# A change to a kernel

A Trainium2 kernel in raw Bass. Each change is traced through the code before it is run; then its result is given, and at the end why.

## The inputs

From the reference program:

~~~python
D_MODEL = 1024
BATCH = 1
SEQ = 1024
DEPTH = 1
DEC_BATCH = 8
DEC_SEQ = 16
PAST_LEN = 128
CHUNK = 64
W_A = 512
CONV_A_WIDTH = 3
N_HEADS = 4
HEAD_K = 128
HEAD_V = 128
W_QK = N_HEADS * HEAD_K
W_VV = N_HEADS * HEAD_V
W_QKV = 2 * W_QK + W_VV
CONV_QKV_WIDTH = 4
D_FF = 4 * D_MODEL
IN_SIZES = (W_A, W_A, W_A, W_QKV, W_VV, N_HEADS, N_HEADS, D_MODEL, D_MODEL)
IN_WIDTH = 3 * W_A + W_QKV + W_VV + 2 * N_HEADS + 2 * D_MODEL
EPS = 1e-6
kernel_name = "hybrid_stream_gconv_gdn_step"
_drawn_inputs = setup_inputs
def setup_inputs(seed: int = 0) -> dict:
    key = jax.random.key(seed)
    ks = jax.random.split(key, 24)
    f32 = jnp.float32
    nrm = lambda k, s, sc: jax.random.normal(k, s, f32) * sc
    dt = jnp.exp(jax.random.uniform(ks[10], (DEPTH, N_HEADS), f32, np.log(1e-3), np.log(1e-1)))
    return {
        "x_prompt": nrm(ks[0], (BATCH, SEQ, D_MODEL), 1.0),
        "x_sample": nrm(ks[1], (DEC_BATCH, DEC_SEQ, D_MODEL), 1.0),
        "state_conv_a": nrm(ks[2], (DEPTH, DEC_BATCH, CONV_A_WIDTH - 1, W_A), 1.0),
        "state_conv_qkv": nrm(ks[3], (DEPTH, DEC_BATCH, CONV_QKV_WIDTH - 1, W_QKV), 1.0),
        "state_delta": nrm(ks[4], (DEPTH, DEC_BATCH, N_HEADS, HEAD_K, HEAD_V), HEAD_K ** -0.5),
        "norm1_g": 1.0 + nrm(ks[5], (DEPTH, D_MODEL), 0.02),
        "w_in": nrm(ks[6], (DEPTH, D_MODEL, IN_WIDTH), D_MODEL ** -0.5),
        "conv_a_w": nrm(ks[7], (DEPTH, CONV_A_WIDTH, W_A), CONV_A_WIDTH ** -0.5),
        "w_a_out": nrm(ks[8], (DEPTH, W_A, D_MODEL), W_A ** -0.5),
        "conv_qkv_w": nrm(ks[9], (DEPTH, CONV_QKV_WIDTH, W_QKV), CONV_QKV_WIDTH ** -0.5),
        "a_log": jnp.log(jax.random.uniform(ks[11], (DEPTH, N_HEADS), f32, 1.0, 16.0)),
        "dt_bias": dt + jnp.log(-jnp.expm1(-dt)),
        "onorm_g": 1.0 + nrm(ks[12], (DEPTH, HEAD_V), 0.02),
        "w_b_out": nrm(ks[13], (DEPTH, W_VV, D_MODEL), W_VV ** -0.5),
        "w_o": nrm(ks[14], (DEPTH, D_MODEL, D_MODEL), D_MODEL ** -0.5),
        "norm2_g": 1.0 + nrm(ks[15], (DEPTH, D_MODEL), 0.02),
        "w_up": nrm(ks[16], (DEPTH, D_MODEL, D_FF), D_MODEL ** -0.5),
        "w_down": nrm(ks[17], (DEPTH, D_FF, D_MODEL), D_FF ** -0.5),
        "final_g": 1.0 + nrm(ks[18], (D_MODEL,), 0.02),
    }
def setup_inputs(seed=0):
    import zlib
    import numpy as np
    out = dict(_drawn_inputs(seed))
    spreads = {}
    factors = {'onorm_g': 8.0, 'norm2_g': 3.423, 'final_g': 2.896}
    for name, (base, spread) in spreads.items():
        noise = np.random.default_rng([zlib.crc32(name.encode()), seed]).standard_normal(out[name].shape)
        drawn = base * np.exp(spread * noise) if base else spread * noise
        out[name] = __import__('jax').numpy.asarray(drawn.astype(out[name].dtype))
    for name, factor in factors.items():
        out[name] = (out[name] * factor).astype(out[name].dtype)
    return out
~~~

## The kernel

This version passes the check below. Parts that the changes do not touch are left out, as marked.

~~~python
from contextlib import ExitStack
import numpy as np
import concourse.bass as bass
from concourse import mybir
ACT = mybir.ActivationFunctionType
ALU = mybir.AluOpType
F32 = mybir.dt.float32
F32R = mybir.dt.float32r
P = 128
D = 1024
KD = D // P
ROWS_P, STREAMS, SLEN = 1024, 8, 16
ROWS = ROWS_P + STREAMS * SLEN
RT = ROWS // P
# ... lines 15 to 18 left out
H = 4
WQKV = 1536
TQ = WQKV // P
# ... lines 22 to 27 left out
EPS = 1e-6
LEVELS = 7
LEVELS_S = 4
NEG = -1.0e30
C_ID, C_ONE, C_INC, C_NEG, C_STR, C_BLK, C_LEV = 0, 128, 256, 512, 768, 1024, 1152
C_SEQ = C_LEV + LEVELS * P
C_SEL = C_SEQ + STREAMS
C_END = C_SEL + 2 * H
# ... lines 36 to 42 left out
    same = (i // SLEN) == (j // SLEN)
    for n, block in enumerate((np.ones((P, P), bool), same)):
# ... lines 45 to 69 left out
def build(nc, x_prompt, x_sample, state_conv_a, state_conv_qkv, state_delta, norm1_g, w_in, conv_a_w,
          w_a_out, conv_qkv_w, a_log, dt_bias, onorm_g, w_b_out, w_o, norm2_g, w_up, w_down, final_g,
          table, y_prompt, y_sample, p_conv_a, p_conv_qkv, p_delta, s_conv_a, s_conv_qkv, s_delta):
    mem = Memory(nc)
    n_names = [0]
    def at(name, shape, dt, offset):
        n_names[0] += 1
        return nc.alloc_sbuf_tensor_at(f"{name}_{n_names[0]}", shape, dt, offset=offset)
    with ExitStack() as stack:
        ps = stack.enter_context(nc.psum_tensor("ps", [P, 8, 512], F32))
# ... lines 80 to 85 left out
        con = keep("con", C_END)
        vec = keep("vec", V_END)
        ba = keep("ba", RT, 2 * H)
        stat = keep("stat", 4, RT)
        half = keep("half", 80)
        hist_q = keep("hist_q", TQ, STREAMS * 3)
        hist_a = keep("hist_a", TA, STREAMS * 2)
        xn_hi = at("xn_hi", [P, KD, ROWS], F32R, mem.xn)
        xn_lo = at("xn_lo", [P, KD, ROWS], F32R, mem.xn + KD * ROWS * 4)
        rows = at("rows", [P, RT, D], F32, mem.h)
        qkv = at("qkv", [P, 3 * H, ROWS], F32, mem.q)
        ident = con[:, C_ID:C_ID + P]
        ones = con[:, C_ONE:C_ONE + P]
# ... lines 99 to 108 stand in the diff
        b.branch_a(w_in)
        b.states_out(3, TA, p_conv_a, s_conv_a)
        b.merge("a", w_in, w_a_out)
        b.recycle()
        b.close(w_o, x_prompt, x_sample, norm2_g, w_up, w_down, final_g, y_prompt, y_sample)
class Builder:
    def __init__(self, nc, stack, ps, at, mem, con, vec, ba, stat, half, hist_q, hist_a, xn_hi, xn_lo,
                 rows, qkv, ident, ones):
        self.nc, self.stack, self.ps, self.at, self.mem = nc, stack, ps, at, mem
        self.con, self.vec, self.ba, self.stat, self.half = con, vec, ba, stat, half
        self.hist_q, self.hist_a, self.xn_hi, self.xn_lo = hist_q, hist_a, xn_hi, xn_lo
        self.rows, self.qkv, self.ident, self.ones = rows, qkv, ident, ones
        self.n_sems, self.live = 0, []
    def sems(self, *names):
        self.n_sems += 1
        made = [self.nc.alloc_semaphore(name=f"{n}_{self.n_sems}") for n in names]
        self.live += made
        return made
    def recycle(self):
        self.nc.clear_and_free_semaphores(self.live)
        self.live = []
        self.nc.all_engine_barrier()
    def three(self, s):
        return self.ps[:, 3 * s:3 * s + 3, 0:NW]
    def product(self, out_set, k_tiles, w_hi, w_lo, x_hi, x_lo):
        nc = self.nc
        for g in range(NT):
            rows = slice(g * NW, (g + 1) * NW)
            for k in range(k_tiles):
                for n, (w, x) in enumerate(((w_hi, x_hi), (w_hi, x_lo), (w_lo, x_hi))):
                    last = nc.tensor.matmul(self.ps[:, 3 * out_set + g, 0:NW], w(k), x[:, k, rows],
# ... lines 140 to 146 stand in the diff
        t, q, h = self.mem.t, self.mem.q, self.mem.h
        raw, hi, lo = self.ring(2, t, t + 8192)
        tile_at = lambda f: q + f * ROWS * 4
# ... lines 150 to 152 left out
        gain = self.at("gain1", [P, D], F32, tile_at(8))
        scaled = [self.at("scaled0", [P, D], F32, tile_at(8) + 4096), self.at("scaled1", [P, D], F32, tile_at(8) + 8192)]
        junk = self.at("junk", [P, D], F32, tile_at(8) + 12288)
        w8 = self.at("w8", [P, KD, 2 * H], F32, tile_at(6))
        w8_hi = self.at("w8_hi", [P, KD, 2 * H], F32R, tile_at(6) + 256)
        w8_pad = self.at("w8_pad", [P, KD, P], F32R, tile_at(7))
        ba_rows = self.at("ba_rows", [4 * H, ROWS], F32, tile_at(5))
        vrow = self.at("vrow", [V_END, P], F32, tile_at(2))
# ... lines 161 to 168 stand in the diff
        v_turned, v_moved, w8_cleared, w8_split, ba_done, ba_moved, ba_turned, ba_out = self.sems(
            "v_turned", "v_moved", "w8_cleared", "w8_split", "ba_done", "ba_moved", "ba_turned", "ba_out")
        hi_done, lo_done, unit_done, pre_done, cleared, conv, tanh_done, out_done = self.sems(
            "hi_done", "lo_done", "unit_done", "pre_done", "cleared", "conv", "tanh_done", "out_done")
# ... lines 173 to 188 left out
        with nc.Block() as block:
            @block.sync
            def _(sp):
# ... lines 192 to 203 left out
                sp.dma_start(gain[:, :], norm1_g.to_broadcast([P, D])).then_inc(gain_in, 16)
                sp.dma_start(self.con[:, 0:C_INC], table[:, 0:C_INC]).then_inc(ident_in, 16)
# ... lines 206 to 212 left out
                for col, src in ((V_G1, norm1_g.rearrange("l (f p) -> (l f) p", p=P)),
# ... lines 214 to 216 left out
                                 (V_ON, onorm_g)):
                    sp.dma_start(vrow[col:col + src.shape[0], :], src).then_inc(loaded, 16)
# ... lines 219 to 224 stand in the diff
            def _(act):
                def square(r):
                    act.wait_ge(x_in[group_of[r]], 16)
                    if r:
                        act.wait_ge(squared, r)
                    nc.scalar.activation(junk[:, :], self.rows[:, r, :], ACT.Square,
                                         accum_out=stat[:, 0, r:r + 1]).then_inc(squared, 1)
# ... lines 232 to 256 left out
                def squash(tile):
                    act.wait_ge(conv, STEPS * tile + 5)
# ... lines 259 to 264 stand in the diff
                rounded(0)
                square(2)
                split(1)
                rounded(1)
                square(3)
# ... lines 270 to 294 left out
                nc.scalar.copy(ba_rows[:, 2 * NW:ROWS], ps[0:4 * H, 6, 0:NW]).then_inc(ba_moved, 1)
                squash(0)
                squash(1)
                for tile in range(2, TQ):
                    if tile + 1 < TQ:
                        split(tile + 1)
# ... lines 301 to 306 stand in the diff
                nc.gpsimd.memset(pre[1][:, 0:3], 0.0).then_inc(cleared, 1)
                nc.gpsimd.memset(w8_pad[:, :, :].bitcast(F32), 0.0).then_inc(w8_cleared, 1)
                pool.wait_ge(half_set, 2)
                for r in range(RT):
# ... lines 311 to 316 stand in the diff
                    dve.wait_ge(squared, r + 1)
                    nc.vector.tensor_scalar(stat[:, 1, r:r + 1], stat[:, 0, r:r + 1], 1.0 / D, EPS,
                                            ALU.mult, ALU.add).then_inc(mean, 1)
                def scale(r):
# ... lines 321 to 325 left out
                    nc.vector.scalar_tensor_tensor(scaled[r % 2][:, :], self.rows[:, r, :], stat[:, 2, r:r + 1],
                                                   gain[:, :], ALU.mult, ALU.mult).then_inc(scaled_ok, 1)
                def left(r):
                    for x in range(2):
                        dve.wait_ge(n_hi, 2 * r + x + 1)
                        at = (slice(None), slice(4 * x, 4 * x + 4), slice(r * P, (r + 1) * P))
                        nc.vector.tensor_tensor(self.xn_lo[at], ps[:, t_bank(r) + x, :].rearrange("p (k c) -> p k c", c=P),
                                                self.xn_hi[at].bitcast(F32), ALU.subtract).then_inc(n_lo, 1)
# ... lines 334 to 336 left out
                def convolve(tile, between):
# ... lines 338 to 343 left out
                    if tile:
                        dve.wait_ge(out_done, 2 * tile)
# ... lines 346 to 350 left out
                    tail = self.tail[:, tile, :]
# ... lines 352 to 358 left out
                    nc.vector.scalar_tensor_tensor(out[:, 0:ROWS_P], th[:, 0:ROWS_P], 1.0,
                                                   acc[:, 0:ROWS_P], ALU.add, ALU.mult).then_inc(out_done, 1)
                    nc.vector.scalar_tensor_tensor(
                        out[:, ROWS_P:ROWS].rearrange("p (s t) -> p s t", t=SLEN),
                        streams(th)[:, :, 0:SLEN], 1.0, streams(acc)[:, :, 0:SLEN],
                        ALU.add, ALU.mult).then_inc(out_done, 1)
                nc.vector.memset(self.half[:, 0:44], -0.5).then_inc(half_set, 1)
                nc.vector.memset(self.half[:, 44:80], 0.5).then_inc(half_set, 1)
# ... lines 367 to 384 left out
                nc.vector.tensor_tensor(w8_pad[:, :, 2 * H:4 * H], w8[:, :, :], w8_hi[:, :, :].bitcast(F32),
                                        ALU.subtract).then_inc(w8_split, 1)
                dve.wait_ge(v_moved, 2)
                rest(2)
                convolve(0, None)
                convolve(1, 3)
# ... lines 391 to 398 stand in the diff
                    pe.wait_ge(scaled_ok, r + 1)
                    if r >= 2:
                        pe.wait_ge(n_lo, 2 * r - 2)
                    for k in range(KD):
                        last = nc.tensor.transpose(ps[:, t_bank(r) + k // 4, k % 4 * P:(k % 4 + 1) * P],
                                                   scaled[r % 2][:, k * P:(k + 1) * P], self.ident)
                    last.then_inc(turned, 1)
                def unit(tile, g, ks=range(KD)):
# ... lines 407 to 414 left out
                    for k in ks:
                        x_at, w = slice(g * NW, (g + 1) * NW), slice(k * P, (k + 1) * P)
                        for m, (y, x) in enumerate(((hi, self.xn_hi), (hi, self.xn_lo), (lo, self.xn_hi))):
                            last = nc.tensor.matmul(ps[:, bank(tile, g), 0:NW], y[:, s, w], x[:, k, x_at],
# ... lines 419 to 424 stand in the diff
                r = 3
                for g in range(2):
                    for tile in range(2):
                        unit(tile, g, range(4))
                        if r < RT:
                            turn(r)
# ... lines 431 to 435 left out
                pe.wait_ge(loaded, 16 * 8)
# ... lines 437 to 455 left out
                for tile in range(2, TQ):
                    for g in range(NT):
                        unit(tile, g)
                    if tile == 2:
                        pe.wait_ge(ba_moved, 2)
                        for r in range(RT):
# ... lines 462 to 467 stand in the diff
        lo = self.at("w_lo", [P, slots, 1024], F32R, split_at + slots * 4096)
        return raw, hi, lo
    def round_hi(self, raw, hi, slot, hi_done):
        self.nc.scalar.copy(hi[:, slot, :], raw[:, slot, :]).then_inc(hi_done, 1)
    def take_lo(self, raw, hi, lo, slot, lo_done):
        self.nc.vector.tensor_tensor(lo[:, slot, :], raw[:, slot, :], hi[:, slot, :].bitcast(F32),
                                     ALU.subtract).then_inc(lo_done, 1)
    def states_out(self, width, tiles, prompt_out, sample_out):
        nc, ps = self.nc, self.ps
        n = width - 1
        m = n * (1 + STREAMS)
        back = self.at("state_rows", [m, tiles * P], F32, self.mem.t)
        turned, copied, stored = self.sems("turned", "copied", "stored")
        per = 4
        with nc.Block() as block:
            @block.tensor
            def _(pe):
                for f in range(tiles):
                    last = nc.tensor.transpose(ps[0:m, f // per, f % per * P:(f % per + 1) * P],
                                               self.tail[:, f, 0:m], self.ident)
                last.then_inc(turned, 1)
            @block.vector
            def _(dve):
                dve.wait_ge(turned, 1)
                nc.vector.tensor_copy(back[:, :].rearrange("p (b c) -> p b c", c=per * P),
                                      ps[0:m, 0:tiles // per, 0:per * P]).then_inc(copied, 1)
            @block.sync
            def _(sp):
                sp.wait_ge(copied, 1)
# ... lines 497 to 615 stand in the diff
        signals = ("ngc", "sg", "gb", "kk", "pq", "ktr", "vtr", "dif", "dec", "egb", "kks", "fm", "ft", "pt", "kt", "vp",
# ... lines 617 to 622 stand in the diff
        part = lambda which, n: qkv[:, which * H:(which + 1) * H, n * P:(n + 1) * P]
        kind = lambda n: int(n == SAMPLE)
        last_level = lambda n: (LEVELS_S if n == SAMPLE else LEVELS) - 1
        idb = con[:, None, C_ID:C_ID + P].to_broadcast([P, H, P])
        per_row = lambda name, n: v[name][:, n, :, None].to_broadcast([P, H, P])
        table = lambda col, n: con[:, None, col + kind(n) * P:col + (kind(n) + 1) * P].to_broadcast([P, H, P])
# ... lines 629 to 635 left out
        def of(n):
            return lanes[n % 2], sem[n % 2], n // 2, 4 * (n % 2)
# ... lines 638 to 643 stand in the diff
                sp.dma_start(p_delta[0, 0].rearrange("h k v -> k h v"), state[:, :, :]).then_inc(stored, 16)
                for h in range(H):
                    sp.wait_ge(s_out, 2 * h + 2)
                    sp.dma_start(s_delta[0, :, h].rearrange("s k v -> k s v"), s_all[:, h, :, :]).then_inc(stored, 16)
                sp.wait_ge(stored, 16 * (H + 1))
            @block.gpsimd
            def _(pool):
                mul = lambda out, x, y: nc.gpsimd.tensor_tensor(out, x, y, ALU.mult)
                def tables(n):
                    b, s, c, _ = of(n)
# ... lines 654 to 659 left out
                    mul(b["ft"][:, :, :], table(C_STR, n), per_row("sigma", n)).then_inc(s["sg"], 1)
                def decayed(n):
                    b, s, c, _ = of(n)
# ... lines 663 to 670 left out
                def rooted(n):
                    b, s, c, _ = of(n)
                    pool.wait_ge(s["osq"], c + 1)
# ... lines 674 to 698 left out
            def _(act):
# ... lines 700 to 717 left out
                def squares(n):
                    b, s, c, z = of(n)
                    act.wait_ge(s["o"], c + 1)
                    if n:
                        act.wait_ge(sem[(n - 1) % 2]["sq"], H * ((n - 1) // 2 + 1))
                    for h in range(H):
                        nc.scalar.activation(junk[:, h, :], bank(z + 1)[:, h, :], ACT.Square,
                                             accum_out=v["osum"][:, n, h:h + 1]).then_inc(s["sq"], 1)
# ... lines 726 to 758 left out
            def _(dve):
# ... lines 760 to 818 left out
                def mean(n):
                    b, s, c, z = of(n)
                    dve.wait_ge(s["sq"], H * (c + 1))
                    nc.vector.scalar_tensor_tensor(v["osq"][:, n, :], v["osum"][:, n, :], 1.0 / P, v["q_eps"][:, n, :],
                                                   ALU.mult, ALU.add).then_inc(s["osq"], 1)
# ... lines 824 to 826 left out
                    tensor(b["on"][:, :, :], bank(z + 1), per_row("f", n), ALU.mult).then_inc(s["on"], 1)
                def spread(h):
                    ww = lanes[SAMPLE % 2]["ww"]
                    tensor(qkv[:, H + h, 0:STREAMS * P].rearrange("p (s c) -> p s c", c=P),
                           ww[:, h, None, :].to_broadcast([P, STREAMS, P]),
                           con[:, C_SEQ:C_SEL, None].to_broadcast([P, STREAMS, P]), ALU.mult).then_inc(wx_done, 1)
# ... lines 833 to 845 left out
                for period in PERIODS:
# ... lines 847 to 852 left out
                        factors(B)
                    if valid(A):
# ... lines 855 to 860 stand in the diff
                    if valid(A):
                        masked(A, 6)
# ... lines 863 to 892 left out
            def _(pe):
                mm, turn = nc.tensor.matmul, nc.tensor.transpose
# ... lines 895 to 964 left out
                def state_rows(n):
# ... lines 966 to 1023 left out
                for period in PERIODS:
# ... lines 1025 to 1029 left out
                    if valid(B):
                        key_products(B)
                    if valid(A):
# ... lines 1033 to 1038 stand in the diff
                        level_begin(A, 5)
                    if valid(B):
                        level_zero(B)
# ... lines 1042 to 1076 left out
    def gate_o(self, w_in):
        nc, ps = self.nc, self.ps
# ... lines 1079 to 1089 left out
        with nc.Block() as block:
            @block.sync
            def _(sp):
                for u in range(H):
                    if u >= 2:
                        sp.wait_ge(lo_done, u - 1)
                    sp.dma_start(raw[:, u % 2, :].rearrange("p (k c) -> p k c", c=P),
                                 cols[:, :, COL_Z + u * P:COL_Z + (u + 1) * P]).then_inc(raw_ready[u % 2], 16)
            @block.scalar
            def _(act):
                for u in range(H + 1):
                    if u < H:
                        act.wait_ge(raw_ready[u % 2], 16 * (u // 2) + 16)
                        if u >= 2:
                            act.wait_ge(projected, u - 1)
                        self.round_hi(raw, hi, u % 2, hi_done)
                    if u:
                        f = u - 1
                        act.wait_ge(projected, f + 1)
                        if f:
                            act.wait_ge(silu, f)
                        nc.scalar.activation(wide(th[:, :]), self.three(f % 2), ACT.Tanh, scale=0.5).then_inc(tanh_done, 1)
                        act.wait_ge(z_free, f + 1)
                        nc.scalar.activation(self.y_hi[:, f, :], gated[:, :], ACT.Copy, scale=0.5).then_inc(y_hi_done, 1)
            @block.vector
            def _(dve):
# ... lines 1116 to 1134 left out
            def _(pe):
                for u in range(H):
                    pe.wait_ge(lo_done, u + 1)
                    if u >= 2:
                        pe.wait_ge(silu, u - 1)
                    self.product(u % 2, KD, lambda k: hi[:, u % 2, k * P:(k + 1) * P],
                                 lambda k: lo[:, u % 2, k * P:(k + 1) * P], self.xn_hi, self.xn_lo
                                 ).then_inc(projected, 1)
    def merge(self, branch, w_in, w_out):
        nc, ps = self.nc, self.ps
# ... lines 1145 to 1151 left out
        prod = self.at("gated_y", [P, ROWS], F32, self.mem.t + 24576)
# ... lines 1153 to 1164 left out
        with nc.Block() as block:
            @block.sync
            def _(sp):
                def loads(i):
                    for s in (0, 2, 1):
                        if later(i):
                            sp.wait_ge(lo_done[s], i)
                        if s < 2:
                            dst = raw[:, s, :].rearrange("p (k c) -> p k c", c=P)
                            src = cols[:, :, bass.ds(i * (2 * P) + (col + s * P), P)]
                        else:
                            dst = raw[:, s, :].rearrange("p (k c) -> p k c", c=2 * P)
                            src = outs[:, :, bass.ds(i * (2 * P), 2 * P)]
                        sp.dma_start(dst, src).then_inc(raw_ready[s], 16)
                for i in range(N):
                    loads(i)
            @block.scalar
            def _(act):
# ... lines 1183 to 1206 left out
            def _(dve):
# ... lines 1208 to 1235 left out
            def _(pe):
# ... lines 1237 to 1253 left out
    def branch_a(self, w_in):
        nc, ps = self.nc, self.ps
# ... lines 1256 to 1263 left out
        self.tail = self.at("tail_a", [P, TA, 18], F32, self.mem.v + 2 * 4736 + 4608)
# ... lines 1265 to 1284 left out
        with nc.Block() as block:
            @block.sync
            def _(sp):
                for u in range(U):
                    if u >= 2:
                        sp.wait_ge(lo_done, u - 1)
                    c = COLS[u % 3] + u // 3 * P
                    sp.dma_start(raw[:, u % 2, :].rearrange("p (k c) -> p k c", c=P),
                                 cols[:, :, c:c + P]).then_inc(raw_ready[u % 2], 16)
            @block.scalar
            def _(act):
# ... lines 1296 to 1313 left out
            def _(dve):
# ... lines 1315 to 1349 left out
            def _(pe):
                for u in range(U):
                    pe.wait_ge(lo_done, u + 1)
                    if u >= 2:
                        f, kind = (u - 2) // 3, (u - 2) % 3
                        pe.wait_ge((c_out, u_in, out)[kind], (f + 1, 3 * f + 3, 3 * f + 3)[kind])
                    self.product(u % 2, KD, lambda k: hi[:, u % 2, k * P:(k + 1) * P],
                                 lambda k: lo[:, u % 2, k * P:(k + 1) * P], self.xn_hi, self.xn_lo
                                 ).then_inc(projected, 1)
    def close(self, w_o, x_prompt, x_sample, norm2_g, w_up, w_down, final_g, y_prompt, y_sample):
        nc, ps, stat = self.nc, self.ps, self.stat
# ... lines 1361 to 1377 left out
        junk = self.at("junk", [P, D], F32, raw_at + 12288)
        assert raw_at + 4 * 4096 + ROWS * 4 <= self.mem.h, (raw_at + 4 * 4096 + ROWS * 4, self.mem.h)
        x_first, x_in = self.sems("x_first", "x_in")
        gain_in, mix_hi, mix_lo, wo_done, added, squared, mean, rooted, scaled_ok = self.sems(
# ... lines 1382 to 1384 left out
        hi_done, lo_done, up_done, relu_done, relu_sq, a_hi_done, a_lo_done, down_done, summed = self.sems(
# ... lines 1386 to 1389 left out
        up = w_up[0].rearrange("(k p) c -> p k c", p=P)
# ... lines 1391 to 1500 left out
            def _(pool):
                for r in range(RT):
                    pool.wait_ge(mean, r + 1)
                    nc.gpsimd.tensor_tensor(stat[:, 2, r:r + 1], stat[:, 1, r:r + 1], self.half[:, 0:1],
                                            ALU.pow).then_inc(rooted, 1)
                for r in range(RT):
                    pool.wait_ge(f_mean, r + 1)
                    nc.gpsimd.tensor_tensor(stat[:, 2, r:r + 1], stat[:, 1, r:r + 1], self.half[:, 0:1],
                                            ALU.pow).then_inc(f_rooted, 1)
# ... lines 1510 to 1611 left out
                def turn(r):
                    pe.wait_ge(scaled_ok, r + 1)
                    if r >= 2:
                        pe.wait_ge(n_lo, 2 * r - 2)
                    for k in range(KD):
                        last = nc.tensor.transpose(ps[:, t_bank(r) + k // 4, k % 4 * P:(k % 4 + 1) * P],
                                                   scaled[:, k * P:(k + 1) * P], self.ident)
                    last.then_inc(turned, 1)
# ... lines 1620 to 1722 left out
~~~

## The check

Each version is built for the chip and then run in the instruction-level simulator with its race detector on. The run must end, and the outputs must be finite and agree with the reference within bounds. A version can fail by a data race, a semaphore race, a deadlock, NaN or inf, wrong values, a read of memory that it has not written, or a refusal by the build. The simulator fills memory that was never written with NaN and refuses most reads of bytes that still belong to an earlier tile.

## Change 1, to the kernel above

~~~diff
--- before.py
+++ after.py
@@ -99,10 +99,8 @@
         b = Builder(nc, stack, ps, at, mem, con, vec, ba, stat, half, hist_q, hist_a, xn_hi, xn_lo,
                     rows, qkv, ident, ones)
         b.front(table, norm1_g, norm2_g, conv_qkv_w, conv_a_w, onorm_g, state_conv_qkv, state_conv_a,
-                x_prompt, x_sample, w_in)
-        b.states_out(4, TQ, p_conv_qkv, s_conv_qkv)
-        b.recycle()
-        b.delta(a_log, dt_bias, state_delta, p_delta, s_delta)
+                x_prompt, x_sample, w_in, a_log, dt_bias)
+        b.delta(state_delta, p_delta, s_delta, p_conv_qkv, s_conv_qkv)
         b.recycle()
         b.gate_o(w_in)
         b.merge("b", w_in, w_b_out)
@@ -140,7 +138,7 @@
                                             start=(k == 0 and n == 0), stop=(k == k_tiles - 1 and n == 2))
         return last
     def front(self, table, norm1_g, norm2_g, conv_qkv_w, conv_a_w, onorm_g, state_conv_qkv, state_conv_a,
-              x_prompt, x_sample, w_in):
+              x_prompt, x_sample, w_in, a_log, dt_bias):
         nc, ps, stat = self.nc, self.ps, self.stat
         L, S0 = padded(4)
         A = L - 3
@@ -161,8 +159,12 @@
         qrow = self.at("qrow", [STREAMS * 3, WQKV], F32, tile_at(2) + 512)
         arow = self.at("arow", [STREAMS * 2, WA], F32, tile_at(2) + 512 + 6144)
         self.tail = self.at("tail_q", [P, TQ, 27], F32, h + 20000)
+        square_of = [self.at(f"square{n}", [P, ROWS], F32, h + 9472 + n * ROWS * 4) for n in range(2)]
+        v, alog, dtb, ea, gseq, egls = self.gate_tables()
         x_in = self.sems(*(f"x_in{n}" for n in range(5)))
         raw_ready = self.sems("raw_ready0", "raw_ready1")
+        gates_in, k_squared, summed, gate_act, gate_dve, gate_pe, root_done = self.sems(
+            "gates_in", "k_squared", "summed", "gate_act", "gate_dve", "gate_pe", "root_done")
         ident_in, gain_in, loaded, w8_in, half_set = self.sems("ident_in", "gain_in", "loaded", "w8_in", "half_set")
         squared, mean, rooted, scaled_ok, turned, n_hi, n_lo = self.sems(
             "squared", "mean", "rooted", "scaled_ok", "turned", "n_hi", "n_lo")
@@ -219,6 +221,8 @@
                 sp.dma_start(qrow[:, :], state_conv_qkv.rearrange("l s t c -> (l s t) c")).then_inc(loaded, 16)
                 sp.dma_start(arow[:, :], state_conv_a.rearrange("l s t c -> (l s t) c")).then_inc(loaded, 16)
                 sp.dma_start(self.con[:, C_INC:C_END], table[:, C_INC:C_END]).then_inc(loaded, 16)
+                sp.dma_start(alog[:, :], a_log.to_broadcast([P, H])).then_inc(gates_in, 16)
+                sp.dma_start(dtb[:, :], dt_bias.to_broadcast([P, H])).then_inc(gates_in, 16)
                 for tile in range(2, TQ):
                     load(tile)
             @block.scalar
@@ -259,6 +263,11 @@
                     if tile:
                         act.wait_ge(out_done, 2 * tile)
                     nc.scalar.activation(th[:, 0:A], acc[:, 0:A], ACT.Tanh, scale=0.5).then_inc(tanh_done, 1)
+                def squares(f):
+                    act.wait_ge(out_done, 2 * f + 2)
+                    if f >= 2:
+                        act.wait_ge(summed, f - 1)
+                    nc.scalar.activation(square_of[f % 2][:, :], self.qkv[:, f, :], ACT.Square).then_inc(k_squared, 1)
                 square(0)
                 square(1)
                 split(0)
@@ -301,6 +310,25 @@
                     for g in range(NT):
                         evacuate(tile, g)
                     squash(tile)
+                    if 1 <= tile <= 2 * H:
+                        squares(tile - 1)
+                    if tile == 2:
+                        squares(0)
+                    if tile == 3:
+                        act.wait_ge(gates_in, 32)
+                        nc.scalar.activation(ea[:, :], alog[:, :], ACT.Exp).then_inc(gate_act, 1)
+                        act.wait_ge(ba_out, 1)
+                        nc.scalar.activation(v["tb"][:, :, :], self.ba[:, :, 0:H], ACT.Tanh, scale=0.5).then_inc(gate_act, 1)
+                        act.wait_ge(gate_dve, 3)
+                        nc.scalar.activation(v["y"][:, :, :], v["ax"][:, :, :], ACT.Exp, scale=-1.0).then_inc(gate_act, 1)
+                    if tile == 9:
+                        act.wait_ge(gate_dve, 22)
+                        nc.scalar.activation(v["eg"][:, :, :], v["gc"][:, :, :], ACT.Exp).then_inc(gate_act, 1)
+                        nc.scalar.activation(v["ekt"][:, :, :], v["glc"][:, :, :], ACT.Exp).then_inc(gate_act, 1)
+                        nc.scalar.activation(v["egl"][:, :, :], ps[:, 6, 64:64 + RT * H].rearrange("p (r c) -> p r c", c=H),
+                                             ACT.Exp).then_inc(gate_act, 1)
+                        nc.scalar.activation(egls[:, :, :], ps[:, 6, 128:128 + STREAMS * H].rearrange("p (r c) -> p r c", c=H),
+                                             ACT.Exp).then_inc(gate_act, 1)
             @block.gpsimd
             def _(pool):
                 nc.gpsimd.memset(pre[0][:, 0:3], 0.0).then_inc(cleared, 1)
@@ -311,6 +339,10 @@
                     pool.wait_ge(mean, r + 1)
                     nc.gpsimd.tensor_tensor(stat[:, 2, r:r + 1], stat[:, 1, r:r + 1], self.half[:, 0:1],
                                             ALU.pow).then_inc(rooted, 1)
+                pool.wait_ge(gate_dve, 24)
+                nc.gpsimd.tensor_tensor(v["root"][:, :, :], v["k_eps"][:, :, :],
+                                        self.half[:, 44:80].rearrange("p (r c) -> p r c", c=H),
+                                        ALU.pow).then_inc(root_done, 1)
             @block.vector
             def _(dve):
                 def mean_of(r):
@@ -391,8 +423,52 @@
                 dve.wait_ge(ba_turned, 1)
                 nc.vector.tensor_copy(self.ba[:, :, :],
                                       ps[:, 4, 0:RT * 2 * H].rearrange("p (r c) -> p r c", c=2 * H)).then_inc(ba_out, 1)
+                vv, tt_, ts_, stt = nc.vector, nc.vector.tensor_tensor, nc.vector.tensor_scalar, nc.vector.scalar_tensor_tensor
+                al = {k: a[:, :, :] for k, a in v.items()}
+                n = [0]
+                def step(ins):
+                    n[0] += 1
+                    ins.then_inc(gate_dve, 1)
+                    dve.wait_ge(gate_dve, n[0])
                 for tile in range(2, TQ):
                     convolve(tile, tile + 2 if tile + 2 < TQ else None)
+                    if tile == 2:
+                        dve.wait_ge(gates_in, 32)
+                        dve.wait_ge(ba_out, 1)
+                        step(tt_(al["xa"], self.ba[:, :, H:2 * H], dtb[:, None, :].to_broadcast([P, RT, H]), ALU.add))
+                        step(ts_(al["sp"], al["xa"], -1.0, None, ALU.mult))
+                        step(tt_(al["ax"], al["xa"], al["sp"], ALU.max))
+                    if tile == 4:
+                        dve.wait_ge(gate_act, 3)
+                        step(ts_(al["den"], al["y"], 2.0, None, ALU.add))
+                        step(vv.reciprocal(al["rec"], al["den"]))
+                        step(tt_(al["sr"], al["y"], al["rec"], ALU.mult))
+                        step(tt_(al["s2"], al["sr"], al["sr"], ALU.mult))
+                        step(ts_(al["poly"], al["s2"], 1.0 / 17, None, ALU.mult))
+                        for k in (15, 13, 11, 9, 7, 5, 3):
+                            step(stt(al["poly"], al["poly"], 1.0 / k, al["s2"], ALU.add, ALU.mult))
+                        step(stt(al["sp"], al["poly"], 1.0, al["sr"], ALU.add, ALU.mult))
+                        step(ts_(al["xa"], al["xa"], 0.0, -0.5, ALU.max, ALU.mult))
+                        step(tt_(al["sp"], al["xa"], al["sp"], ALU.subtract))
+                        step(stt(al["g"], al["sp"], 2.0, ea[:, None, :].to_broadcast([P, RT, H]), ALU.mult, ALU.mult))
+                        assert n[0] == 19, n
+                        step(tt_(gseq[:, :, :], self.con[:, C_SEQ:C_SEL, None].to_broadcast([P, STREAMS, H]),
+                                 v["g"][:, RT - 1, None, :].to_broadcast([P, STREAMS, H]), ALU.mult))
+                    if tile == 8:
+                        dve.wait_ge(gate_pe, 1)
+                        step(vv.tensor_copy(al["gc"], ps[:, 6, 0:RT * H].rearrange("p (r c) -> p r c", c=H)))
+                        step(tt_(al["glc"], ps[:, 6, 64:64 + RT * H].rearrange("p (r c) -> p r c", c=H), al["gc"],
+                                 ALU.subtract))
+                        step(ts_(al["beta"], al["tb"], 0.5, 0.5, ALU.mult, ALU.add))
+                    if tile == 10:
+                        dve.wait_ge(summed, 2 * H)
+                        sums = ps[:, 5, 0:2 * H * RT].rearrange("p (h r) -> p r h", r=RT)
+                        step(ts_(al["k_eps"], sums[:, :, H:2 * H], 4 * EPS, None, ALU.add))
+                        step(ts_(al["q_eps"], sums[:, :, 0:H], 4 * EPS, P * EPS, ALU.add, ALU.mult))
+                        step(vv.reciprocal(al["rk2"], al["k_eps"]))
+                        step(tt_(al["sigma"], al["beta"], al["rk2"], ALU.mult))
+                dve.wait_ge(root_done, 1)
+                step(ts_(al["vr"], al["root"], 0.5, None, ALU.mult))
             @block.tensor
             def _(pe):
                 def turn(r):
@@ -419,6 +495,12 @@
                                                     start=(k == 0 and m == 0), stop=(k == KD - 1 and m == 2))
                     if ks[-1] == KD - 1:
                         last.then_inc(unit_done, 1)
+                def sums(f):
+                    pe.wait_ge(k_squared, f + 1)
+                    for r in range(RT):
+                        last = nc.tensor.matmul(ps[:, 5, f * RT + r:f * RT + r + 1], square_of[f % 2][:, r * P:(r + 1) * P],
+                                                self.con[:, C_ONE:C_ONE + 1], start=True, stop=True)
+                    last.then_inc(summed, 1)
                 pe.wait_ge(ident_in, 16)
                 for r in range(3):
                     turn(r)
@@ -462,6 +544,34 @@
                             last = nc.tensor.matmul(ps[:, 4, r * 2 * H:(r + 1) * 2 * H], ba_rows[:, r * P:(r + 1) * P],
                                                     self.con[0:4 * H, C_SEL:C_SEL + 2 * H], start=True, stop=True)
                         last.then_inc(ba_turned, 1)
+                    if 3 <= tile < 3 + 2 * H:
+                        sums(tile - 3)
+                    if tile == 7:
+                        pe.wait_ge(gate_dve, 20)
+                        mm, con = nc.tensor.matmul, self.con
+                        gp = v["g"][:, 0:RT - 1, :].rearrange("p r c -> p (r c)")
+                        gs = v["g"][:, RT - 1, :]
+                        a, b = H * (RT - 1), H * RT
+                        mm(ps[:, 6, 0:a], con[:, C_INC:C_INC + P], gp, start=True, stop=True)
+                        mm(ps[:, 6, a:b], con[:, C_INC + P:C_INC + 2 * P], gs, start=True, stop=True)
+                        mm(ps[:, 6, 64:64 + a], self.ones, gp, start=True, stop=True)
+                        mm(ps[:, 6, 64 + a:64 + b], con[:, C_BLK:C_BLK + P], gs, start=True, stop=True)
+                        mm(ps[:, 6, 128:128 + STREAMS * H], self.ones, gseq[:, :, :].rearrange("p s c -> p (s c)"),
+                           start=True, stop=True).then_inc(gate_pe, 1)
+    def gate_tables(self):
+        at = [self.mem.h + RT * D * 4 - 4544]
+        def small(name, *free):
+            a = self.at(name, [P, *free], F32, at[0])
+            at[0] += -(-int(np.prod(free)) * 4 // 32) * 32
+            return a
+        names = ("tb", "beta", "xa", "ax", "y", "den", "rec", "sr", "s2", "poly", "sp", "g", "gc", "eg", "glc", "ekt",
+                 "egl", "k_eps", "rk2", "sigma", "root", "vr", "q_eps", "osq", "f", "osum")
+        v = {n: small(n, RT, H) for n in names}
+        alog, dtb, ea = small("alog", H), small("dtb", H), small("ea", H)
+        gseq, egls = small("gseq", STREAMS, H), small("egls", STREAMS, H)
+        assert at[0] <= self.mem.h + RT * D * 4, at[0] - self.mem.h
+        self.gates, self.egls = v, egls
+        return v, alog, dtb, ea, gseq, egls
     def ring(self, slots, raw_at, split_at):
         raw = self.at("w_raw", [P, slots, 1024], F32, raw_at)
         hi = self.at("w_hi", [P, slots, 1024], F32R, split_at)
@@ -497,119 +607,25 @@
                 sp.dma_start(prompt_out.rearrange("l b t c -> (l b t) c"), back[0:n, :]).then_inc(stored, 16)
                 sp.dma_start(sample_out.rearrange("l s t c -> (l s t) c"), back[n:m, :]).then_inc(stored, 16)
                 sp.wait_ge(stored, 32)
-    def delta(self, a_log, dt_bias, state_delta, p_delta, s_delta):
-        nc, ps, con, ba = self.nc, self.ps, self.con, self.ba
+    def delta(self, state_delta, p_delta, s_delta, conv_prompt, conv_sample):
         at, t = self.at, [self.mem.t]
         def small(name, *free):
             a = at(name, [P, *free], F32, t[0])
             t[0] += -(-int(np.prod(free)) * 4 // 32) * 32
             return a
-        names = ("tb", "beta", "xa", "ax", "y", "den", "rec", "sr", "s2", "poly", "sp", "g", "gc", "eg", "glc", "ekt",
-                 "egl", "k_eps", "rk2", "sigma", "root", "vr", "q_eps", "osq", "f", "osum")
-        v = {n: small(n, RT, H) for n in names}
-        alog, dtb, ea = small("alog", H), small("dtb", H), small("ea", H)
-        gseq, egls = small("gseq", STREAMS, H), small("egls", STREAMS, H)
-        s_all = small("s_all", H, STREAMS, P)
-        state, sd, junk = small("state", H, P), small("sd", H, P), small("junk", H, P)
-        square = [at(f"square{n}", [P, ROWS], F32, t[0] + n * ROWS * 4) for n in range(2)]
         lanes = []
         for n in range(2):
             b = {k: small(f"{k}{n}", H, P) for k in ("dec", "ft", "egb", "kt", "vp", "pt", "qg", "kg", "ti", "tt")}
             b["yy"], b["ww"], b["on"] = b["egb"], b["ti"], b["vp"]
             lanes.append(b)
-        assert t[0] <= self.mem.h + RT * D * 4, (t[0] - self.mem.h)
-        (loaded, squared, summed, act_done, dve_done, pool_done, pe_done) = self.sems(
-            "loaded", "squared", "summed", "act_done", "dve_done", "pool_done", "pe_done")
-        with nc.Block() as block:
-            @block.sync
-            def _(sp):
-                sp.dma_start(alog[:, :], a_log.to_broadcast([P, H])).then_inc(loaded, 16)
-                sp.dma_start(dtb[:, :], dt_bias.to_broadcast([P, H])).then_inc(loaded, 16)
-            @block.scalar
-            def _(act):
-                for f in range(2 * H):
-                    if f >= 2:
-                        act.wait_ge(summed, f - 1)
-                    nc.scalar.activation(square[f % 2][:, :], self.qkv[:, f, :], ACT.Square).then_inc(squared, 1)
-                nc.scalar.activation(v["tb"][:, :, :], ba[:, :, 0:H], ACT.Tanh, scale=0.5).then_inc(act_done, 1)
-                act.wait_ge(loaded, 32)
-                nc.scalar.activation(ea[:, :], alog[:, :], ACT.Exp).then_inc(act_done, 1)
-                act.wait_ge(dve_done, 3)
-                nc.scalar.activation(v["y"][:, :, :], v["ax"][:, :, :], ACT.Exp, scale=-1.0).then_inc(act_done, 1)
-                act.wait_ge(pe_done, 1)
-                act.wait_ge(dve_done, 22)
-                nc.scalar.activation(v["eg"][:, :, :], v["gc"][:, :, :], ACT.Exp).then_inc(act_done, 1)
-                nc.scalar.activation(v["ekt"][:, :, :], v["glc"][:, :, :], ACT.Exp).then_inc(act_done, 1)
-                nc.scalar.activation(v["egl"][:, :, :], ps[:, 2, 0:RT * H].rearrange("p (r c) -> p r c", c=H),
-                                     ACT.Exp).then_inc(act_done, 1)
-                nc.scalar.activation(egls[:, :, :], ps[:, 3, 0:STREAMS * H].rearrange("p (r c) -> p r c", c=H),
-                                     ACT.Exp).then_inc(act_done, 1)
-            @block.gpsimd
-            def _(pool):
-                pool.wait_ge(dve_done, 24)
-                nc.gpsimd.tensor_tensor(v["root"][:, :, :], v["k_eps"][:, :, :],
-                                        self.half[:, 44:80].rearrange("p (r c) -> p r c", c=H),
-                                        ALU.pow).then_inc(pool_done, 1)
-            @block.vector
-            def _(dve):
-                n = [0]
-                def step(ins):
-                    n[0] += 1
-                    ins.then_inc(dve_done, 1)
-                    dve.wait_ge(dve_done, n[0])
-                vv, tt_, ts_, stt = nc.vector, nc.vector.tensor_tensor, nc.vector.tensor_scalar, nc.vector.scalar_tensor_tensor
-                al = {k: a[:, :, :] for k, a in v.items()}
-                dve.wait_ge(loaded, 32)
-                step(tt_(al["xa"], ba[:, :, H:2 * H], dtb[:, None, :].to_broadcast([P, RT, H]), ALU.add))
-                step(ts_(al["sp"], al["xa"], -1.0, None, ALU.mult))
-                step(tt_(al["ax"], al["xa"], al["sp"], ALU.max))
-                dve.wait_ge(act_done, 3)
-                step(ts_(al["den"], al["y"], 2.0, None, ALU.add))
-                step(vv.reciprocal(al["rec"], al["den"]))
-                step(tt_(al["sr"], al["y"], al["rec"], ALU.mult))
-                step(tt_(al["s2"], al["sr"], al["sr"], ALU.mult))
-                step(ts_(al["poly"], al["s2"], 1.0 / 17, None, ALU.mult))
-                for k in (15, 13, 11, 9, 7, 5, 3):
-                    step(stt(al["poly"], al["poly"], 1.0 / k, al["s2"], ALU.add, ALU.mult))
-                step(stt(al["sp"], al["poly"], 1.0, al["sr"], ALU.add, ALU.mult))
-                step(ts_(al["xa"], al["xa"], 0.0, -0.5, ALU.max, ALU.mult))
-                step(tt_(al["sp"], al["xa"], al["sp"], ALU.subtract))
-                step(stt(al["g"], al["sp"], 2.0, ea[:, None, :].to_broadcast([P, RT, H]), ALU.mult, ALU.mult))
-                assert n[0] == 19, n
-                step(tt_(gseq[:, :, :], con[:, C_SEQ:C_SEL, None].to_broadcast([P, STREAMS, H]),
-                         v["g"][:, RT - 1, None, :].to_broadcast([P, STREAMS, H]), ALU.mult))
-                dve.wait_ge(pe_done, 1)
-                step(vv.tensor_copy(al["gc"], ps[:, 1, 0:RT * H].rearrange("p (r c) -> p r c", c=H)))
-                step(tt_(al["glc"], ps[:, 2, 0:RT * H].rearrange("p (r c) -> p r c", c=H), al["gc"], ALU.subtract))
-                dve.wait_ge(act_done, 1)
-                step(ts_(al["beta"], al["tb"], 0.5, 0.5, ALU.mult, ALU.add))
-                dve.wait_ge(summed, 2 * H)
-                sums = ps[:, 0, 0:2 * H * RT].rearrange("p (h r) -> p r h", r=RT)
-                step(ts_(al["k_eps"], sums[:, :, H:2 * H], 4 * EPS, None, ALU.add))
-                step(ts_(al["q_eps"], sums[:, :, 0:H], 4 * EPS, P * EPS, ALU.add, ALU.mult))
-                step(vv.reciprocal(al["rk2"], al["k_eps"]))
-                step(tt_(al["sigma"], al["beta"], al["rk2"], ALU.mult))
-                dve.wait_ge(pool_done, 1)
-                step(ts_(al["vr"], al["root"], 0.5, None, ALU.mult))
-            @block.tensor
-            def _(pe):
-                for f in range(2 * H):
-                    pe.wait_ge(squared, f + 1)
-                    for r in range(RT):
-                        last = nc.tensor.matmul(ps[:, 0, f * RT + r:f * RT + r + 1], square[f % 2][:, r * P:(r + 1) * P],
-                                                con[:, C_ONE:C_ONE + 1], start=True, stop=True)
-                    last.then_inc(summed, 1)
-                pe.wait_ge(dve_done, 20)
-                gp = v["g"][:, 0:RT - 1, :].rearrange("p r c -> p (r c)")
-                gs = v["g"][:, RT - 1, :]
-                nc.tensor.matmul(ps[:, 1, 0:H * (RT - 1)], con[:, C_INC:C_INC + P], gp, start=True, stop=True)
-                nc.tensor.matmul(ps[:, 1, H * (RT - 1):H * RT], con[:, C_INC + P:C_INC + 2 * P], gs, start=True, stop=True)
-                nc.tensor.matmul(ps[:, 2, 0:H * (RT - 1)], self.ones, gp, start=True, stop=True)
-                nc.tensor.matmul(ps[:, 2, H * (RT - 1):H * RT], con[:, C_BLK:C_BLK + P], gs, start=True, stop=True)
-                nc.tensor.matmul(ps[:, 3, 0:STREAMS * H], self.ones, gseq[:, :, :].rearrange("p s c -> p (s c)"),
-                                 start=True, stop=True).then_inc(pe_done, 1)
-        self.delta_lanes(v, egls, s_all, state, sd, junk, lanes, state_delta, p_delta, s_delta)
-    def delta_lanes(self, v, egls, s_all, state, sd, junk, lanes, state_delta, p_delta, s_delta):
+        s_all = at("s_all", [P, H, STREAMS, P], F32, t[0])
+        t[0] = self.mem.h + 22016
+        state, sd, junk = small("state", H, P), small("sd", H, P), small("junk", H, P)
+        assert t[0] <= self.mem.h + RT * D * 4 - 4544
+        self.delta_lanes(self.gates, self.egls, s_all, state, sd, junk, lanes, state_delta, p_delta, s_delta,
+                         conv_prompt, conv_sample)
+    def delta_lanes(self, v, egls, s_all, state, sd, junk, lanes, state_delta, p_delta, s_delta,
+                    conv_prompt, conv_sample):
         nc, ps, con, qkv = self.nc, self.ps, self.con, self.qkv
         SAMPLE = RT - 1
         gain = self.vec[:, V_ON:V_ON + 1]
@@ -617,6 +633,9 @@
                    "kg", "qg", "x", "yy", "t0", "tr", "tt", "p", "ti", "fin", "tl", "ks", "rr", "u", "ww", "o", "s",
                    "sq", "osq", "f", "on", "otr", "oout")
         sem = [dict(zip(signals, self.sems(*(f"{s}{n}_done" for s in signals)))) for n in range(2)]
+        tails_turned, tails_out, tails_stored = self.sems("tails_turned", "tails_out", "tails_stored")
+        M_TAIL = 3 * (1 + STREAMS)
+        tails = self.at("state_rows", [M_TAIL, WQKV], F32, self.mem.t + 2 * 10 * 2048)
         state_done, sd_done, s_in, zeroed, wx_done, s_halves, s_decay_d, s_decay_p, s_out, stored = self.sems(
             "state_done", "sd_done", "s_in", "zeroed", "wx_done", "s_halves", "s_decay_d", "s_decay_p", "s_out", "stored")
         bank = lambda n: ps[:, n, :].rearrange("p (h c) -> p h c", c=P)
@@ -638,6 +657,10 @@
         with nc.Block() as block:
             @block.sync
             def _(sp):
+                sp.wait_ge(tails_out, 1)
+                sp.dma_start(conv_prompt.rearrange("l b t c -> (l b t) c"), tails[0:3, :]).then_inc(tails_stored, 16)
+                sp.dma_start(conv_sample.rearrange("l s t c -> (l s t) c"), tails[3:M_TAIL, :]).then_inc(tails_stored, 16)
+                sp.wait_ge(tails_stored, 32)
                 for h in range(H):
                     sp.dma_start(s_all[:, h, :, :], state_delta[0, :, h].rearrange("s k v -> k s v")).then_inc(s_in, 16)
                 sp.wait_ge(state_done, RT - 1)
@@ -855,6 +878,10 @@
                         masked(A, 5)
                     if valid(B):
                         first(B)
+                        if B == 0:
+                            dve.wait_ge(tails_turned, 1)
+                            nc.vector.tensor_copy(tails[:, :].rearrange("p (b c) -> p b c", c=512),
+                                                  ps[0:M_TAIL, 4:7, :]).then_inc(tails_out, 1)
                         keys(B)
                         masked(B, 1)
                         values(B)
@@ -1033,6 +1060,12 @@
                         level_end(A, 4)
                     if valid(B):
                         query_products(B)
+                    if B == 0:
+                        for f in range(TQ):
+                            last = turn(ps[0:M_TAIL, 4 + f // 4, f % 4 * P:(f % 4 + 1) * P], self.tail[:, f, :], self.ident)
+                        last.then_inc(tails_turned, 1)
+                    if B == 1:
+                        pe.wait_ge(tails_out, 1)
                     if valid(old):
                         turn_output(old)
                     if valid(A):
~~~

### Trace

1. The diff in order.
 - The build calls: `states_out(4, ...)` and one `b.recycle()` go; `front` takes `a_log, dt_bias`; `delta` takes the two conv outputs.
 - `front` set-up: `square_of` at h+9472 (two of 4608 bytes), `gate_tables()` at the last 4544 bytes of `rows`, seven semaphores.
 - sync: two loads `alog`, `dtb` on `gates_in`.
 - scalar: `squares(f)`, then gate activations at tiles 3 and 9.
 - gpsimd: the `root` pow.
 - vector: gate steps at tiles 2, 4, 8, 10 and the end.
 - tensor: `sums(f)` into bank 5, gate matmuls into bank 6 at tile 7.
 - `gate_tables`, a smaller `delta`, `tails` moved into the lanes block, banks 4 to 6 at B == 0.

2. Layout of `rows`. It holds RT*D*4 = 9*4096 = 36864 bytes from h. Row tile r covers [4096r, 4096r+4096). `square_of` covers h+9472 to h+18688, in rows 2 to 4. `self.tail` is 12*27*4 = 1296 bytes, h+20000 to 21296. The gate tables start at h+32320, in row 7 (28672 to 32768), and run through row 8. Sizes: 26 names of 9*4*4 = 144 bytes round to 160, giving 4160; alog, dtb and ea take 32 each, 96; gseq and egls take 8*4*4 = 128 each, 256. The sum is 4512 ≤ 4544, so the assert holds.

3. Do the `alog` and `dtb` loads land on live bytes of `rows`? Offsets: alog at 32320+4160 = 36480, dtb at 36512. Those are bytes of row 8, [32768, 36864), local 3712 to 3760. Row 8 is filled by an `x_in` load earlier on the sync queue, and is read by `square(8)` and `scale(8)`. On sync the new loads follow
`sp.dma_start(self.con[:, C_INC:C_END], ...)` and precede `for tile in range(2, TQ): load(tile)`. No wait appears among the added lines, nor in the printed loads of lines 206 to 221. The Trainium skill says that completion of DMAs is not ordered by the issuing queue, so the x load of row 8 and the `alog` load are unordered writes unless a sync wait stands before them. Lines 192 to 203 and 206 to 212 are left out and could hold a wait, for example for `raw` slots or for `scaled_ok`.

4. Which waits could stand there? The tiles that hold `vrow`, `qrow` and `arow` are in the qkv region (tile_at(2)), apart from rows, so those loads need no wait on scaled. `con` and `gain` also have their own bytes. In the passing code, no printed load after x needs row 8 to be consumed. Sync prefetches of `load(0)` and `load(1)` need no slot wait, as there are two raw slots; `load(2)` needs its slot to be free, and it comes after the new loads. Reading row 8 happens late: `scale(r)` needs `squared`, `mean` and `rooted` for r = 8, and `turn(8)` is interleaved with `unit`s. For the version to be race free, sync would have to wait on something like `scaled_ok >= 9` before the `con` or `alog` loads. Nothing printed supplies it. The passing code has a wait at `dve.wait_ge(x_in...)`-like lines only for reads. The question stays open on the hidden lines, with the printed ones pointing to an overwrite.

5. Is there some reason for an unseen wait on x consumption? w8 sits at tile_at(6), gain at tile_at(8), `scaled` at tile_at(8)+4096, `ba_rows` at tile_at(5), `vrow` at tile_at(2). `pre`, `acc` and `th` are declared on left-out lines (150 to 152) and may lie in h: `self.tail` itself sits at h+20000, in row 4 (16384 to 20480) and row 5. `tail` is written by vector during `convolve`, after `rest(2)`, when all rows are scaled on the same engine. So the h region is reused only after the rows are done, by engines that follow that point. The printed DMA loads of lines 206 to 221 all target other bytes. `load(tile)` goes to `raw` at t. So the sync queue had no need of a rows wait before this change.

6. The other writes into `rows`. Scalar `squares(0)` waits `out_done >= 2`, which comes after `convolve(0)`, after `rest(2)`, so rows are consumed. `tb` and `ea` follow at tile 3. Vector gate steps run at tile 2 and later. These close on order.
 `square_of` ends at 18688, under 20000. What precedes at h+0 to 9472 is `pre`/`acc`-like tiles of length L = padded(4): 1027+8*19 = 1179 words, 4716 bytes, about 4736 padded; two make 9472. The match closes that edge.

7. `squares` order on scalar: tile 2 runs `squares(1)` and then `squares(0)`. `k_squared` is 1 after f = 1 and 2 after f = 0. `sums(f)` waits f+1: `sums(0)` at tensor tile 3 waits for 1, which `squares(1)` alone meets, and reads `square_of[0]`. Is tile 1 inside that loop? The loop is `for tile in range(2, TQ)`, so the guard `1 <= tile` first fires at 2 with f = 1. Thus `sums(0)` can start after `squares(1)` while `squares(0)` is still to write `square_of[0]`. Its data is unwritten there or under write: a race by count.
 Could tensor be held otherwise? `sums(0)` follows the units of tile 3, whose bank waits concern evacuations. If the banks alternate in two sets, unit(3) needs evacuation of tile 1, done before scalar's tile 2 squares. Nothing printed forces `squares(0)` first, so the pair is unordered. The sum for f = 1 waits for 2, which is fine.

8. Deadlock checks. Scalar tile 2 `squares(1)` waits out_done 4, from `convolve(1)`, already queued. Scalar tile 3 waits `gate_dve >= 3`: vector tile 2 steps come after `convolve(2)`, which needs squash(2), done. Vector tile 4 waits gate_act 3, met at scalar tile 3. Tensor tile 7 waits gate_dve 20, from vector tile 4. Vector tile 8 waits gate_pe 1. Scalar tile 9 waits 22; beta makes 23. Vector tile 10 waits summed 8, and `sums(7)` is at tensor tile 10. Pool waits 24: count 23 + k_eps = 24. No cycle found.

9. The lanes block: `tails` at t+40960 is the start of `s_all`. The sync waits `tails_stored` 32 before loading it. `tails` is 27 by 6144 bytes, within `s_all`'s 16384. Banks 4 to 6 belong to lane 1; B == 1 waits `tails_out` at tensor, though `key_products(B)` for B = 1 precede that line; hidden lines decide which banks it uses.

10. Weighing. Two faults stand: the `alog`/`dtb` loads over row 8 with no printed wait, and `sums(0)` let through by `squares(1)`. Both are unordered accesses that the race detector reports; the first is met early. The forecast is a data race.

Verdict before the run: it fails with a data race (chance of passing: 6 in 100).

### Result

The version failed with a data race.

~~~text
RaceCondition: Single-core race (core 0)
WRITE(alog_59_107) without proper synchronization with prior op WRITE(rows_10_58) that updates x_in4_1 to 16, but this WRITE only waited on x_in4_1 >= 0. Both are SDMA packets (numbered per (queue, engine) ring, over the whole run, in the order their producers registered them): prior is packets on HWDGE queue of SP (qSPDynamicHW) engines 0,1,2,3,4,5,6,7,8,9,10,11,12,13,14,15 (#8 on engine 0); current is packets on HWDGE queue of SP (qSPDynamicHW) engines 0,1,2,3,4,5,6,7,8,9,10,11,12,13,14,15 (#18 on engine 0): same ring (engine 0), but no packet from #8 up to (not including) #18 carries DMB or [cut]
Prior Instruction I-123 :  SP DMACopy out=[dt.float32@rows_10_58_set+8192:[[9216, 128], [1, 1024]]] in=[dt.float32@in_x_sample_set:[[1024, 128], [1, 1024]]] queue=qSPDynamicHW mode=Copy oob_is_err=True cce_op=AluOpType.bypass single_packet=False ant_dge_precooked=True  update:S[x_in4_1]+=16
Current Instruction I-133 :  SP DMACopy out=[dt.float32@alog_59_107_set:[[4, 128], [1, 4]]] in=[dt.float32@in_a_log_set:[[0, 128], [1, 4]]] queue=qSPDynamicHW mode=Copy oob_is_err=True cce_op=AluOpType.bypass single_packet=False ant_dge_precooked=True  update:S[gates_in_3]+=16
~~~

## Trying a fix

Step 3 found this fault: `x_in4_1` belongs to the prior write `rows_10_58`, the `x_sample` load of row 8, packet #8; `alog_59_107` is current packet #18, which waited only for 0. Sync must wait for `scaled_ok` 9, which also covers `dtb`. Step 7's order of `squares(1)` and `squares(0)` needs mending too.

~~~diff
--- before.py
+++ after.py
@@ -222,4 +222,5 @@
                 sp.dma_start(arow[:, :], state_conv_a.rearrange("l s t c -> (l s t) c")).then_inc(loaded, 16)
                 sp.dma_start(self.con[:, C_INC:C_END], table[:, C_INC:C_END]).then_inc(loaded, 16)
+                sp.wait_ge(scaled_ok, RT)
                 sp.dma_start(alog[:, :], a_log.to_broadcast([P, H])).then_inc(gates_in, 16)
                 sp.dma_start(dtb[:, :], dt_bias.to_broadcast([P, H])).then_inc(gates_in, 16)
@@ -311,8 +312,8 @@
                         evacuate(tile, g)
                     squash(tile)
+                    if tile == 2:
+                        squares(0)
                     if 1 <= tile <= 2 * H:
                         squares(tile - 1)
-                    if tile == 2:
-                        squares(0)
                     if tile == 3:
                         act.wait_ge(gates_in, 32)
~~~

`scaled_ok` reaches 9 only after `scale(8)`, which follows `square(8)` and the x load, so both gate loads come after every use of row 8. The wait delays `load(2)`, but the two-slot ring cannot take tile 2's split before tile 0's last unit, which itself needs `turn(8)`, so no cycle is likely. `squares(0)` now gives count 1. What remains is the lanes block, where `key_products(1)` precedes the `tails_out` wait, and hidden bank use. Chance of passing: 77 in 100.

The patched version passed the check.

The run confirms that sync's wait on `scaled_ok` orders both gate loads and brings no deadlock; the patched version was not run on a chip. It cures the fault. It holds `load(2)` back too, since that load stands after the wait on the same queue. The forecast's ring argument guessed at left-out waits. The `squares` swap mends a wrong count that the printed code shows, but no run tested it alone.

## Why change 1 failed

The rule is in the Trainium skill's DMA page: writes of two DMAs on one ring are not ordered by the ring, and only the full completion count orders them. Before the change, `alog` and `dtb` lay at `mem.t`, outside `rows`, and were loaded in a later block than `front`. The wait cures because `scaled_ok` 9 also follows `square(8)`, which waited for the `x_in` of its row.

A chip could be harmed. If `alog` and `dtb` land over x before `scale(8)` reads it, columns 928 to 931 and 936 to 939 are wrong in every partition; if they land before `square(8)`, the sum of squares that scales the whole row is wrong too. If they land after both reads, nothing is lost. If x lands last, the gates use x values. An order between the two writes alone would not have sufficed.

The trace in hindsight. Steps 2 and 3 decided it: the byte offsets and the missing wait on sync. Step 4 misquotes: "`dve.wait_ge(x_in...)`-like lines". The printed wait is `act.wait_ge(x_in[group_of[r]], 16)`, on scalar. Steps 3 and 4 left the unseen sync lines open; the message settles that they hold no wait that orders the loads. The layout of `pre` and `acc`, the formula for `padded(4)` in step 6, the writer of `tail` in step 5 and the two alternating bank sets in step 7 were guesses about left-out lines. For `pre` the guess is false: gpsimd clears `pre[0][:, 0:3]` and `pre[1][:, 0:3]` first in its stream, with no wait, so in a version that passes `pre` cannot lie at h+0 to h+9472, where the x loads write.

Step 7's second fault follows from the printed code, unless a wait in the left-out lines of `unit` holds `sums(0)` back; the message does not show it. The patched version lacks it, since `squares(0)` now comes first. Step 9's doubt about banks 4 to 6 was not reported in the passing run.

To carry over. When a small table is moved into the tail of a large buffer and loaded by DMA, compute its byte range, then require that the issuing queue wait for something that comes after both the earlier load of those bytes and their last read. When work per tile is reordered under a counting semaphore, check that the n-th increment still belongs to the n-th item.
